# Expert output accumulation: half of the output tiles kept in PSUM across the early-tile groups, with y_added counts and row-job pacing adjusted

A Trainium2 kernel in raw Bass, reviewed for correctness before it was run.

## The reference

~~~python
import math
import jax, jax.numpy as jnp
from jax import lax
import numpy as np
D_MODEL = 1024
BATCH = 1
SEQ = 1024
DEPTH = 1
GLA_HEADS = 4
GLA_DK = 64
GLA_DV = 128
GLA_GATE_RANK = 16
GLA_GATE_TAU = 16.0
GLA_CHUNK = 64
DIFF_HEADS = 4
DIFF_DK = 64
DIFF_DV = 2 * DIFF_DK
ROPE_DIM = DIFF_DK // 4
ROPE_THETA = 500000.0
Q_BLOCK = 128
MIX_WIDTH = GLA_HEADS * GLA_DV + DIFF_HEADS * DIFF_DV
IN_SPLITS = [
    GLA_HEADS * GLA_DK,
    GLA_HEADS * GLA_DK,
    GLA_HEADS * GLA_DV,
    GLA_GATE_RANK,
    GLA_HEADS * GLA_DV,
    2 * DIFF_HEADS * DIFF_DK,
    2 * DIFF_HEADS * DIFF_DK,
    DIFF_HEADS * DIFF_DV,
]
IN_WIDTH = int(sum(IN_SPLITS))
SPLIT_IDX = [int(v) for v in np.cumsum(IN_SPLITS)[:-1]]
PEER_HEADS = 8
PEER_NKEYS = 128
PEER_EXPERTS = PEER_NKEYS * PEER_NKEYS
PEER_QDIM = 256
PEER_TOPK = 16
PEER_TOKEN_BLOCK = 128
RMS_EPS = 1e-6
kernel_name = "hymba_gla_diffattn_peer_block"
def rms_norm(x, g):
    xf = x.astype(jnp.float32)
    y = xf * lax.rsqrt(jnp.mean(xf * xf, axis=-1, keepdims=True) + RMS_EPS)
    return (y * g.astype(jnp.float32)).astype(x.dtype)
def rope_tables(positions):
    inv_freq = ROPE_THETA ** (-jnp.arange(0, ROPE_DIM, 2, dtype=jnp.float32) / ROPE_DIM)
    ang = positions.astype(jnp.float32)[..., None] * inv_freq
    return jnp.cos(ang), jnp.sin(ang)
def partial_rope(t, cos, sin):
    half = ROPE_DIM // 2
    x1 = t[..., :half].astype(jnp.float32)
    x2 = t[..., half:ROPE_DIM].astype(jnp.float32)
    rot = jnp.concatenate([x1 * cos - x2 * sin, x2 * cos + x1 * sin], axis=-1).astype(t.dtype)
    return jnp.concatenate([rot, t[..., ROPE_DIM:]], axis=-1)
def gla_chunked(q, k, v, log_a):
    B, H, S, dk = q.shape
    dv = v.shape[-1]
    n = S // GLA_CHUNK
    f32 = jnp.float32
    q = q.astype(f32).reshape(B, H, n, GLA_CHUNK, dk)
    k = k.astype(f32).reshape(B, H, n, GLA_CHUNK, dk)
    v = v.astype(f32).reshape(B, H, n, GLA_CHUNK, dv)
    b = jnp.cumsum(log_a.astype(f32).reshape(B, H, n, GLA_CHUNK, dk), axis=-2)
    b_end = b[..., -1:, :]
    q_t = q * jnp.exp(b)
    k_t = k * jnp.exp(-b)
    causal = jnp.tril(jnp.ones((GLA_CHUNK, GLA_CHUNK), dtype=bool))
    att = jnp.where(causal, jnp.einsum('bhncd,bhnsd->bhncs', q_t, k_t), 0.0)
    o_intra = jnp.einsum('bhncs,bhnsv->bhncv', att, v)
    chunk_kv = jnp.einsum('bhncd,bhncv->bhndv', k * jnp.exp(b_end - b), v)
    decay_end = jnp.exp(b_end[..., 0, :])
    def step(state, inp):
        dec, kv = inp
        return dec[..., None] * state + kv, state
    init = jnp.zeros((B, H, dk, dv), f32)
    _, states = lax.scan(step, init, (jnp.moveaxis(decay_end, 2, 0), jnp.moveaxis(chunk_kv, 2, 0)))
    states = jnp.moveaxis(states, 0, 2)
    o_inter = jnp.einsum('bhncd,bhndv->bhncv', q_t, states)
    return (o_intra + o_inter).reshape(B, H, S, dv)
def gla_mixer(gq, gk, gv, ga, gr, w_gate, b_gate, g_out):
    B, S, _ = gq.shape
    to_heads = lambda t, d: t.reshape(B, S, GLA_HEADS, d).transpose(0, 2, 1, 3)
    q = to_heads(gq, GLA_DK) * (GLA_DK ** -0.5)
    k = to_heads(gk, GLA_DK)
    v = to_heads(gv, GLA_DV)
    log_a = jax.nn.log_sigmoid((ga @ w_gate + b_gate).astype(jnp.float32)) / GLA_GATE_TAU
    log_a = to_heads(log_a, GLA_DK)
    o = gla_chunked(q, k, v, log_a).astype(gv.dtype)
    o = rms_norm(o, g_out).transpose(0, 2, 1, 3).reshape(B, S, GLA_HEADS * GLA_DV)
    return o * jax.nn.silu(gr)
def diff_mixer(dq, dk, dv, cos, sin, g_q, g_k, lq1, lk1, lq2, lk2, g_sub, lambda_init):
    B, S, _ = dq.shape
    q = dq.reshape(B, S, DIFF_HEADS, 2, DIFF_DK).transpose(0, 2, 3, 1, 4)
    k = dk.reshape(B, S, DIFF_HEADS, 2, DIFF_DK).transpose(0, 2, 3, 1, 4)
    v = dv.reshape(B, S, DIFF_HEADS, DIFF_DV).transpose(0, 2, 1, 3)
    c = cos[:, None, None]
    s_ = sin[:, None, None]
    q = partial_rope(rms_norm(q, g_q), c, s_)
    k = partial_rope(rms_norm(k, g_k), c, s_)
    lam = (jnp.exp(jnp.sum(lq1.astype(jnp.float32) * lk1.astype(jnp.float32)))
           - jnp.exp(jnp.sum(lq2.astype(jnp.float32) * lk2.astype(jnp.float32))) + lambda_init)
    scale = DIFF_DK ** -0.5
    nb = S // Q_BLOCK
    qb = jnp.moveaxis(q.reshape(B, DIFF_HEADS, 2, nb, Q_BLOCK, DIFF_DK), 3, 0)
    kidx = jnp.arange(S)
    def block(args):
        qblk, i = args
        sc = jnp.einsum('bhmqd,bhmkd->bhmqk', qblk, k).astype(jnp.float32) * scale
        qidx = i * Q_BLOCK + jnp.arange(Q_BLOCK)
        sc = jnp.where(kidx[None, :] <= qidx[:, None], sc, -jnp.inf)
        p = jax.nn.softmax(sc, axis=-1)
        a = p[:, :, 0] - lam * p[:, :, 1]
        return jnp.einsum('bhqk,bhkv->bhqv', a.astype(v.dtype), v)
    o = lax.map(block, (qb, jnp.arange(nb)))
    o = jnp.moveaxis(o, 0, 2).reshape(B, DIFF_HEADS, S, DIFF_DV)
    o = rms_norm(o, g_sub) * (1.0 - lambda_init)
    return o.transpose(0, 2, 1, 3).reshape(B, S, DIFF_HEADS * DIFF_DV)
def peer_mixer(x2, w_q, sub_keys, u, v):
    B, S, D = x2.shape
    T = B * S
    xt = x2.reshape(T, D)
    q = (xt @ w_q).reshape(T, PEER_HEADS, 2, PEER_QDIM // 2)
    s = jnp.einsum('thpd,hpkd->thpk', q, sub_keys).astype(jnp.float32)
    s_top, i_top = lax.top_k(s, PEER_TOPK)
    cand_s = (s_top[:, :, 0, :, None] + s_top[:, :, 1, None, :]).reshape(T, PEER_HEADS, PEER_TOPK * PEER_TOPK)
    cand_i = (i_top[:, :, 0, :, None] * PEER_NKEYS + i_top[:, :, 1, None, :]).reshape(T, PEER_HEADS, PEER_TOPK * PEER_TOPK)
    best_s, best_pos = lax.top_k(cand_s, PEER_TOPK)
    idx = jnp.take_along_axis(cand_i, best_pos, axis=-1)
    g = jax.nn.softmax(best_s, axis=-1).astype(x2.dtype)
    nblk = T // PEER_TOKEN_BLOCK
    E = PEER_HEADS * PEER_TOPK
    xb = xt.reshape(nblk, PEER_TOKEN_BLOCK, D)
    ib = idx.reshape(nblk, PEER_TOKEN_BLOCK, E)
    gb = g.reshape(nblk, PEER_TOKEN_BLOCK, E)
    def block(args):
        xc, ic, gc = args
        h = jnp.einsum('td,ted->te', xc, jnp.take(u, ic, axis=0))
        a = jax.nn.gelu(h, approximate=False) * gc
        return jnp.einsum('te,ted->td', a, jnp.take(v, ic, axis=0))
    return lax.map(block, (xb, ib, gb)).reshape(B, S, D)
def setup_inputs(seed: int = 0) -> dict:
    key = jax.random.key(seed)
    ks = jax.random.split(key, 24)
    f32 = jnp.float32
    L, D = DEPTH, D_MODEL
    nrm = lambda k, shape, sc: jax.random.normal(k, shape, f32) * sc
    x = jax.random.normal(ks[0], (BATCH, SEQ, D), f32)
    offsets = jax.random.randint(ks[1], (BATCH, 1), 0, 4096, dtype=jnp.int32)
    positions = (jnp.arange(SEQ, dtype=jnp.int32)[None, :] + offsets).astype(jnp.int32)
    return {
        "x": x,
        "positions": positions,
        "g_mix": 1.0 + nrm(ks[2], (L, D), 0.1),
        "w_in": nrm(ks[3], (L, D, IN_WIDTH), D ** -0.5),
        "w_gla_gate": nrm(ks[4], (L, GLA_GATE_RANK, GLA_HEADS * GLA_DK), GLA_GATE_RANK ** -0.5),
        "b_gla_gate": nrm(ks[5], (L, GLA_HEADS * GLA_DK), 0.1),
        "g_gla_out": 1.0 + nrm(ks[6], (L, GLA_DV), 0.1),
        "g_q": 1.0 + nrm(ks[7], (L, DIFF_DK), 0.1),
        "g_k": 1.0 + nrm(ks[8], (L, DIFF_DK), 0.1),
        "lambda_q1": nrm(ks[9], (L, DIFF_DK), 0.1),
        "lambda_k1": nrm(ks[10], (L, DIFF_DK), 0.1),
        "lambda_q2": nrm(ks[11], (L, DIFF_DK), 0.1),
        "lambda_k2": nrm(ks[12], (L, DIFF_DK), 0.1),
        "g_diff_sub": 1.0 + nrm(ks[13], (L, DIFF_DV), 0.1),
        "w_out": nrm(ks[14], (L, MIX_WIDTH, D), MIX_WIDTH ** -0.5),
        "g_ffn": 1.0 + nrm(ks[15], (L, D), 0.1),
        "w_peer_q": nrm(ks[16], (L, D, PEER_HEADS * PEER_QDIM), D ** -0.5),
        "peer_sub_keys": nrm(ks[17], (L, PEER_HEADS, 2, PEER_NKEYS, PEER_QDIM // 2), (PEER_QDIM // 2) ** -0.5),
        "peer_u": nrm(ks[18], (L, PEER_EXPERTS, D), D ** -0.5),
        "peer_v": nrm(ks[19], (L, PEER_EXPERTS, D), 0.5),
    }
def reference(x, positions, g_mix, w_in, w_gla_gate, b_gla_gate, g_gla_out, g_q, g_k,
              lambda_q1, lambda_k1, lambda_q2, lambda_k2, g_diff_sub, w_out, g_ffn,
              w_peer_q, peer_sub_keys, peer_u, peer_v):
    cos, sin = rope_tables(positions)
    h = x
    for l in range(DEPTH):
        lambda_init = 0.8 - 0.6 * math.exp(-0.3 * l)
        xn = rms_norm(h, g_mix[l])
        proj = xn @ w_in[l]
        gq, gk, gv, ga, gr, dq, dk, dv = jnp.split(proj, SPLIT_IDX, axis=-1)
        o_gla = gla_mixer(gq, gk, gv, ga, gr, w_gla_gate[l], b_gla_gate[l], g_gla_out[l])
        o_diff = diff_mixer(dq, dk, dv, cos, sin, g_q[l], g_k[l], lambda_q1[l], lambda_k1[l],
                            lambda_q2[l], lambda_k2[l], g_diff_sub[l], lambda_init)
        h = h + jnp.concatenate([o_gla, o_diff], axis=-1) @ w_out[l]
        h = h + peer_mixer(rms_norm(h, g_ffn[l]), w_peer_q[l], peer_sub_keys[l], peer_u[l], peer_v[l])
    return h
_drawn_inputs = setup_inputs
def setup_inputs(seed=0):
    import zlib
    import numpy as np
    out = dict(_drawn_inputs(seed))
    spreads = {}
    factors = {'lambda_q1': 2.794, 'lambda_k1': 5.286}
    for name, (base, spread) in spreads.items():
        noise = np.random.default_rng([zlib.crc32(name.encode()), seed]).standard_normal(out[name].shape)
        drawn = base * np.exp(spread * noise) if base else spread * noise
        out[name] = __import__('jax').numpy.asarray(drawn.astype(out[name].dtype))
    for name, factor in factors.items():
        out[name] = (out[name] * factor).astype(out[name].dtype)
    return out
~~~

## The kernel before

This version passed the check below.

Parts that the change does not touch are left out, as marked.

~~~python
import itertools
from contextlib import ExitStack
import numpy as np
import concourse.bass as bass
from concourse import mybir
F32 = mybir.dt.float32
F16 = mybir.dt.float16
BF16 = mybir.dt.bfloat16
I32 = mybir.dt.int32
U32 = mybir.dt.uint32
ALU = mybir.AluOpType
ACT = mybir.ActivationFunctionType
AX = mybir.AxisListType
P = 128
SEQ = 1024
D = 1024
KT = D // P
NT = SEQ // P
HALF = 512
GLA_H, GLA_DK, GLA_DV, GLA_RANK, GLA_TAU, CHUNK = 4, 64, 128, 16, 16.0, 64
DIFF_H, DIFF_DK, DIFF_DV = 4, 64, 128
ROPE = DIFF_DK // 4
HROPE = ROPE // 2
ROPE_THETA = 500000.0
LAMBDA_INIT = 0.8 - 0.6 * float(np.exp(-0.3 * 0))
EPS = 1e-6
PEER_H, NKEYS, QDIM, TOPK = 8, 128, 256, 16
PICKS = PEER_H * TOPK
NS = 2
ND = NT - NS
DSEQ = ND * P
DHALF = DSEQ // 2
HT = NT - 1
HID = DSEQ - P
HHALF = HID // 2
HAT = DSEQ - P
S_ACT = 16.0
S_W = 64.0
UNSCALE = 1.0 / (S_ACT * S_W)
BASE = 64
# ... lines 41 to 53 left out
class Space:
    def __init__(self, nc, ctx, tag):
        self.nc, self.ctx, self.tag = nc, ctx, tag
    def sb(self, name, shape, dt=F32, side=None):
        return self.ctx.enter_context(self.nc.sbuf_tensor(f"{self.tag}_{name}", shape, dt, side=side))
    def ps(self, name, shape, dt=F32):
        return self.ctx.enter_context(self.nc.psum_tensor(f"{self.tag}_{name}", shape, dt))
    def sem(self, name):
        return self.nc.alloc_semaphore(f"{self.tag}_{name}")
# ... lines 63 to 65 left out
class Constants:
# ... lines 67 to 161 left out
    def finish(self, dve):
# ... lines 163 to 165 left out
        c.link(nc.vector.scalar_tensor_tensor(T.neg_lam[:], self.lame[:, 1:2], -LAMBDA_INIT, self.lame[:, 0:1],
                                              ALU.add, ALU.subtract))
def split_mm(pe, out, a_hi, a_lo, b_hi, b_lo, first, last):
    pe.matmul(out, a_hi, b_hi, start=first, stop=False)
    pe.matmul(out, a_hi, b_lo, start=False, stop=False)
    return pe.matmul(out, a_lo, b_hi, start=False, stop=last)
COLS = [("qk", 0, 512), ("ga", 1024, GLA_RANK), ("gv", 512, 512), ("gr", 1040, 512), ("dq", 1552, 512),
        ("dk", 2064, 512), ("dv", 2576, 512)]
GA_T = SEQ // 4
XR = 4
NCH = SEQ // CHUNK
# ... lines 177 to 180 left out
TURN_KEYS, STATES = -5, -4
SCORES, MASKS, OUTPUTS, COPIES, NORMS, TURNS_O, HALVES = 1, 2, 3, 4, 5, 6, 7
# ... lines 183 to 185 left out
def project_in(nc, io, T):
    KVR = 4
    with ExitStack() as ctx:
        S = Space(nc, ctx, "a")
# ... lines 190 to 256 left out
        PIECES = KT // 2
# ... lines 258 to 615 left out
        def _(pe):
# ... lines 617 to 644 left out
            def scores(t):
# ... lines 646 to 655 left out
                last.then_inc(att_done, 1)
            def outputs(t):
                pe.wait_ge(masked, t + 1)
                if t:
# ... lines 660 to 740 left out
NU = NT * DIFF_H
UNITS = [(b, h) for b in range(NT) for h in range(DIFF_H)]
FIRST_STEP, LAST_STEP = -DIFF_H, NU + DIFF_H
def tile_at(step, first):
    b, off = divmod(step - first, DIFF_H)
    return [b] if off == 0 and 0 <= b < NT else []
def unit_at(step, ahead):
    return [step + ahead] if 0 <= step + ahead < NU else []
QK, QK_LOW = -DIFF_H, -DIFF_H + 1
SUM, TURN, TURN_LOW = DIFF_H + 1, DIFF_H + 2, DIFF_H + 3
# ... lines 751 to 758 left out
def diff_attention(nc, io, T):
    SCALE = DIFF_DK ** -0.5
    with ExitStack() as ctx:
        S = Space(nc, ctx, "d")
# ... lines 763 to 832 left out
        def _(pe):
# ... lines 834 to 848 left out
            def scores(u, m):
# ... lines 850 to 856 left out
                for k0 in range(0, keys, HALF):
                    k1 = min(keys, k0 + HALF)
                    toks = slice(b * P, (b + 1) * P)
                    split_mm(pe, sc[:, k0:k1], q_hi[r, h, toks], q_lo[r, h, toks], k_hi[r, h, k0:k1],
                             k_lo[r, h, k0:k1], True, k1 < keys)
                pe.matmul(sc[:, b * P:keys], ident[:], causal[:], start=False, stop=True).then_inc(scored[m], 1)
            def turn_probs(u, n):
                b, h = UNITS[u]
# ... lines 865 to 1010 left out
def project_out(nc, io, T):
    with ExitStack() as ctx:
        S = Space(nc, ctx, "o")
# ... lines 1014 to 1121 left out
S_U = 64.0
EARLY_R = 2
EARLY_S = 4
EARLY_RING = 2
ROWS = 5
HELD_JOBS = 38
SPREAD_JOBS = 0
BLOCK = 64
NBLOCK = DSEQ // BLOCK
TB = 32
NTB = DSEQ // TB
HEAD_TILES = (2, 3, 2, 3, 3, 2, 3, 6)
N_RETRIEVE = sum(HEAD_TILES)
N_EARLY = N_RETRIEVE + EARLY_S * NBLOCK
class EarlyTiles:
    def __init__(self, nc, io, T, S, ring, first, count):
        self.nc, self.T, self.ring = nc, T, ring
        rows = io.peer_u[0, first * P:(first + count) * P, :]
# ... lines 1140 to 1163 left out
    def prime_gpsimd(self, pool):
        pool.sem_inc(self.u_lo_done, BASE)
    def load(self, sp, c, b, again=True):
        if again:
            sp.wait_ge(self.u_turned, (c - 1) * self.ring + b + 1)
        sp.dma_start(self.u_in[b][:], self.u_rows[c, b]).then_inc(self.u_loaded[b], 16)
    def keep(self, queue, c, b):
        queue.wait_ge(self.gelu_done, BASE + 2 * (c * self.ring + b) + 2)
        queue.dma_start(self.kept_rows[c, b], self.gel[b][:]).then_inc(self.kept[b], 16)
    def all_kept(self, sp, count):
# ... lines 1174 to 1181 left out
    def split(self, act, c, b):
        n = c * self.ring + b
        act.wait_ge(self.u_turned, n + 1)
        act.wait_ge(self.hid_done, BASE + 2 * (n - self.ring) + 2)
        self.nc.scalar.activation(self.u_hi[b][:], self.u_ps[:], ACT.Copy, scale=S_U).then_inc(self.u_hi_done, 1)
        act.wait_ge(self.u_lo_done, BASE + n)
        self.nc.scalar.activation(self.u_all[:], self.u_ps[:], ACT.Copy, scale=S_U).then_inc(self.u_all_done, 1)
    def low(self, pool, c, b):
        n = c * self.ring + b
        pool.wait_ge(self.u_hi_done, n + 1)
        pool.wait_ge(self.u_all_done, BASE + n + 1)
        self.nc.gpsimd.tensor_tensor(self.u_lo[b][:], self.u_all[:], self.u_hi[b][:],
                                     ALU.subtract).then_inc(self.u_lo_done, 1)
    def hidden(self, pe, c, b, half):
        n = c * self.ring + b
        if half == 0:
            pe.wait_ge(self.u_lo_done, BASE + n + 1)
        pe.wait_ge(self.gelu_done, BASE + 2 * (n - 1) + half + 1)
        toks = slice(NS * P + half * HHALF, NS * P + (half + 1) * HHALF)
        for k in range(KT):
# ... lines 1202 to 1204 left out
    def gelu(self, act, c, b, half):
# ... lines 1206 to 1209 left out
        self.nc.scalar.activation(self.gel[b][:, half * HHALF:(half + 1) * HHALF], self.hid[half], ACT.Gelu,
                                  scale=1.0 / (S_U * S_ACT)).then_inc(self.gelu_done, 1)
NSET = 2 * PEER_H
PAIRINGS = ((0, 1, 16), (1, 3, 8), (4, 4, 4), (8, 8, 1))
NCAND = sum(n * width for _, n, width in PAIRINGS)
FLOOR = -3.0e38
def retrieve(nc, io, T):
    with ExitStack() as ctx:
        S = Space(nc, ctx, "r")
        E = EarlyTiles(nc, io, T, S, EARLY_R, 0, N_RETRIEVE)
# ... lines 1220 to 1277 left out
        PAIRS_OF = {h: range((h - 2) * 4, (h - 1) * 4) for h in range(2, PEER_H - 1)}
# ... lines 1279 to 1302 left out
        def _(pe):
            E.prime_tensor(pe)
            def queries(h, slot, first=False, sets=(0, 1)):
                pe.wait_ge(w_lo_done, h + 1)
                for m, half in ((m, half) for m in sets for half in range(2)):
# ... lines 1308 to 1356 left out
        def _(act):
# ... lines 1358 to 1363 left out
            def queries_out(h, sets=(0, 1)):
                for m, half in ((m, half) for m in sets for half in range(2)):
                    r = 2 * m + half
                    act.wait_ge(q_done, 4 * h + r + 1)
                    nc.scalar.activation(q_t[:, m, half * HALF:(half + 1) * HALF],
                                         bank[r][:].rearrange("p a b -> p (a b)"), ACT.Copy,
                                         scale=UNSCALE).then_inc(q_out, 1)
            def scores_out(h, first=False, sets=(0, 1)):
                if not first:
                    act.wait_ge(s_used, h)
# ... lines 1374 to 1474 left out
        def _(dve):
# ... lines 1476 to 1505 left out
            def index_sum(h, n):
                dve.wait_ge(matched, 2 * h + n + 1)
                nc.vector.tensor_reduce(picked[n][:, :, h * TOPK:(h + 1) * TOPK],
                                        match[:, n].rearrange("p a (t k) -> p t k a", t=NT), AX.X,
                                        ALU.add).then_inc(index_done, 1)
            def index_held(first, last):
                dve.wait_ge(index_done, last // TOPK * 2)
                nc.vector.scalar_tensor_tensor(T.h_index[:, first:last], picked[0][:, HT, first:last], float(NKEYS),
                                               picked[1][:, HT, first:last], ALU.mult, ALU.add).then_inc(held_index, 1)
            def totals(h):
                dve.wait_ge(weighted, h + 1)
# ... lines 1517 to 1582 left out
BANK_T = 4
S_G = 1024.0
def spread_weights(nc, io, T):
    RING = 4
    STEPS = BLOCK // BANK_T
    with ExitStack() as ctx:
        S = Space(nc, ctx, "e")
        E = EarlyTiles(nc, io, T, S, EARLY_RING, N_RETRIEVE, EARLY_S * NBLOCK)
# ... lines 1591 to 1605 left out
        F = T.first
# ... lines 1607 to 1619 left out
        HBLOCK = HAT // BLOCK - 1
        UJOBS = PICKS - HELD_JOBS
        JOB_STEPS = HBLOCK * STEPS + 2
        HALVES = {(r * STEPS + 1) // (2 * EARLY_S): (r // 2, r % 2) for r in range(2 * EARLY_S)}
        @block.vector
        def _(dve):
# ... lines 1626 to 1645 left out
            ALL = NBLOCK * STEPS
# ... lines 1647 to 1670 left out
        def _(pe):
            E.prime_tensor(pe)
            pe.sem_inc(spread, BASE)
            def turn_held(blk):
                pe.wait_ge(h_a_done, 1)
                pe.wait_ge(E.u_all_done, BASE + (blk + 1) * EARLY_S)
                pe.transpose(E.u_ps[:, 0, :], T.h_hid[:], T.ident[:]).then_inc(h_turned, 1)
                pe.wait_ge(h_out, 1)
            def step(blk, last, held=False):
                for s in range(STEPS):
                    n, r = blk * STEPS + s, s % RING
# ... lines 1682 to 1703 left out
            def turn(b):
                for k in range(KT):
                    last = pe.transpose(E.u_ps[:, k, :], F.u_in[b][:, k * P:(k + 1) * P], T.ident[:])
                last.then_inc(next_turned, 1)
            pe.wait_ge(next_loaded, 32)
            turn(0)
            pe.wait_ge(next_lo, 1)
            turn(1)
            pe.wait_ge(E.gelu_done, BASE + 2 * EARLY_S * NBLOCK)
            for half in range(2):
                toks = slice(NS * P + half * HHALF, NS * P + (half + 1) * HHALF)
                for k in range(KT):
                    last = split_mm(pe, E.hid[half], F.u_hi[0][:, k, :], F.u_lo[0][:, k, :], T.act_hi[:, k, toks],
                                    T.act_lo[:, k, toks], k == 0, k == KT - 1)
                last.then_inc(next_hidden, 1)
        @block.scalar
        def _(act):
# ... lines 1721 to 1727 left out
            def held_out():
                act.wait_ge(h_turned, 1)
                nc.scalar.activation(w_t[:, HAT:], E.u_ps[:, 0, :], ACT.Copy, scale=S_A).then_inc(h_out, 1)
            def step(blk, last, held=False):
                for s in range(STEPS):
                    n, r = blk * STEPS + s, s % RING
# ... lines 1734 to 1737 left out
                    nc.scalar.activation(stage[slot][:, :, at:at + BANK_T],
                                         tab[r][:].rearrange("p t i -> p i t"), ACT.Copy).then_inc(out, 1)
                    if held and s == 3:
                        gelu_held()
                    if s in HALVES:
                        b, half = HALVES[s]
                        if half == 0 and b + 1 < EARLY_S:
                            E.split(act, *ring_at(blk, b + 1))
                        elif half == 0 and not last:
                            if held:
                                held_out()
                            E.split(act, *ring_at(blk + 1, 0))
                        E.gelu(act, *ring_at(blk, b), half)
            E.split(act, 0, 0)
            with act.Fori(0, HBLOCK) as blk:
                step(blk, False)
            step(HBLOCK, False, held=True)
            for blk in range(HBLOCK + 1, NBLOCK):
                step(blk, blk == NBLOCK - 1)
            for b in range(2):
                act.wait_ge(next_turned, b + 1)
                nc.scalar.activation(F.u_hi[b][:], E.u_ps[:], ACT.Copy, scale=S_U).then_inc(next_hi, 1)
            for half in range(2):
                act.wait_ge(next_hidden, half + 1)
                nc.scalar.activation(F.gel[0][:, half * HHALF:(half + 1) * HHALF], E.hid[half], ACT.Gelu,
                                     scale=1.0 / (S_U * S_ACT))
        @block.gpsimd
        def _(pool):
            E.prime_gpsimd(pool)
            def fetch(q):
                if q >= ROWS:
                    pool.wait_ge(row_used, q - ROWS + 1)
                nc.gpsimd.indirect_dma_start(
                    out=F.rows[q % ROWS][:], out_offset=None, in_=io.peer_u[0],
                    in_offset=bass.IndirectOffsetOnAxis(ap=T.h_index[:, HELD_JOBS + q:HELD_JOBS + q + 1] if q < UJOBS
                                                        else T.row_index[:, 0, q - UJOBS:q - UJOBS + 1],
                                                        axis=0)).then_inc(row_loaded[q % ROWS], 16)
            assert UJOBS % ROWS == 0
            JOB_TILES = JOB_STEPS * EARLY_S // STEPS
            fetched = 0
            for n in range(EARLY_S * NBLOCK):
                upto = min(UJOBS + ROWS, UJOBS * n // JOB_TILES + ROWS)
                for q in range(fetched, upto):
                    fetch(q)
# ... lines 1782 to 1786 left out
        def _(sp):
            def step(blk, last):
                for b in range(EARLY_S):
                    if b + EARLY_RING + 1 < EARLY_S or not last:
                        E.load(sp, *ring_at(blk, b + EARLY_RING + 1))
                    E.keep(sp, *ring_at(blk, b))
# ... lines 1793 to 1797 left out
            for b in range(EARLY_RING):
                E.load(sp, 0, b, again=False)
            E.load(sp, *ring_at(0, EARLY_RING))
            for b in range(2):
                rows = slice((N_EARLY + b) * P, (N_EARLY + b + 1) * P)
                sp.dma_start(F.u_in[b][:], io.peer_u[0, rows, :]).then_inc(next_loaded, 16)
            with sp.Fori(0, NBLOCK - 1) as blk:
                step(blk, False)
            step(NBLOCK - 1, True)
            for b in range(2):
                rows = slice((N_EARLY + 2 + b) * P, (N_EARLY + 3 + b) * P)
                sp.wait_ge(next_turned, b + 1)
                sp.dma_start(F.u_in[b][:], io.peer_u[0, rows, :]).then_inc(next_loaded, 16)
            for slot in range(2):
                sp.wait_ge(stored[slot], BASE + 16 * NBLOCK)
            sp.wait_ge(next_loaded, 64)
            E.all_kept(sp, EARLY_S * NBLOCK)
S_A = 64.0
GROUP = 4
NE = NKEYS
def experts(nc, io, T):
    LOOP = 2 * GROUP
    LATE = (NE - N_EARLY) // LOOP
    TURNS = NE // LOOP
    with ExitStack() as ctx:
        S = Space(nc, ctx, "f")
        v_in = [S.sb(f"v_in{b}", [P, D]) for b in range(2)]
        g_in = [S.sb(f"g_in{b}", [P, NTB, GROUP * TB]) for b in range(2)]
        u_in, u_hi, u_lo = T.first.u_in, T.first.u_hi, T.first.u_lo
        gel = [T.first.gel[0], S.sb("gel1", [P, DSEQ])]
        a_hi = [[S.sb(f"a_hi{g}{j}", [P, DSEQ], F16) for j in range(GROUP)] for g in range(2)]
        a_lo = [[S.sb(f"a_lo{g}{j}", [P, DSEQ], F16) for j in range(GROUP)] for g in range(2)]
        v_hi = [[S.sb(f"v_hi{g}{j}", [P, D], F16) for j in range(GROUP)] for g in range(2)]
        v_lo = [[S.sb(f"v_lo{g}{j}", [P, D], F16) for j in range(GROUP)] for g in range(2)]
        rows, row_hid = T.first.rows, T.row_hid
        row_a = S.sb("row_a", [P, NS, PICKS])
        u_ps = S.ps("u_ps", [P, KT, P])
        hid = [S.ps(f"hid{b}", [P, 2, HALF])[:, :, 0:HHALF] for b in range(2)]
        y = [S.ps(f"y{b}", [P, HALF]) for b in range(2)]
        v_loaded = [S.sem(f"v_loaded{b}") for b in range(2)]
        g_loaded = [S.sem(f"g_loaded{b}") for b in range(2)]
        u_loaded = [S.sem(f"u_loaded{b}") for b in range(2)]
        gel_loaded = [S.sem(f"gel_loaded{b}") for b in range(2)]
        u_turned = S.sem("u_turned")
        u_hi_done = S.sem("u_hi_done")
        u_lo_done = S.sem("u_lo_done")
        hid_done = S.sem("hid_done")
        gelu_done = S.sem("gelu_done")
        stored = S.sem("stored")
        y_done = S.sem("y_done")
        v_hi_done = S.sem("v_hi_done")
        a_hi_done = S.sem("a_hi_done")
        held_done = S.sem("held_done")
        a_done = S.sem("a_done")
        a_lo_done = S.sem("a_lo_done")
        y_added = S.sem("y_added")
        v_lo_done = S.sem("v_lo_done")
        row_loaded = [S.sem(f"row_loaded{b}") for b in range(ROWS)]
        row_used = S.sem("row_used")
        row_gelu = S.sem("row_gelu")
        row_a_done = S.sem("row_a_done")
        block = ctx.enter_context(nc.Block())
        YB = ND * (D // HALF)
        YS = YB // GROUP
        y_place = [(k // 2, k % 2) for k in range(YB)]
        UROWS = NS * PICKS
        JOBS = 2 * UROWS
        EARLY_FROM = LATE * LOOP
        LATE_JOBS = JOBS - SPREAD_JOBS - 2 * N_EARLY
        def jobs_before(n):
            late, early = min(n, EARLY_FROM), max(n - EARLY_FROM, 0)
            return min(JOBS, SPREAD_JOBS + LATE_JOBS * max(late - GROUP, 0) // (EARLY_FROM - GROUP) + 2 * early)
        def place(q):
            return q % UROWS // PICKS, q % PICKS
        @block.sync
        def _(sp):
            u_v = io.peer_u[0, N_EARLY * P:NE * P, :].rearrange("(c m p) d -> c m p d", m=LOOP, p=P)
            kept_v = T.kept.rearrange("(c m p) t -> c m p t", m=LOOP, p=P)
            out_v = io.out[0].rearrange("(t p) d -> p t d", p=P)
            def step(c, view, early=False, first=False):
                at, count = (0, N_EARLY) if early else (N_EARLY, NE - N_EARLY)
                v_v = io.peer_v[0, at * P:(at + count) * P, :].rearrange("(c m p) d -> c m p d", m=LOOP, p=P)
                g_v = T.dense[:, :, at * TB:(at + count) * TB].rearrange("b j (c g r) -> c g j b r", g=2,
                                                                              r=GROUP * TB)
                def load_g(g, n):
                    sp.wait_ge(a_done, BASE + n - GROUP)
                    sp.wait_ge(held_done, BASE + n - GROUP)
                    sp.dma_start(g_in[g][:], g_v[view, g]).then_inc(g_loaded[g], 16)
                def load_u(n, m):
                    sp.wait_ge(u_turned, BASE + n - 1)
                    sp.dma_start(u_in[m % 2][:], u_v[view, m]).then_inc(u_loaded[m % 2], 16)
                for m in range(LOOP):
                    n = c * LOOP + m
                    if m % GROUP == 0:
                        load_g(m // GROUP, n)
                    if early:
                        sp.wait_ge(a_lo_done, BASE + n - 1)
                        sp.dma_start(gel[m % 2][:, 0:HID], kept_v[view, m]).then_inc(gel_loaded[m % 2], 16)
                    elif first and 2 <= m < LOOP - 2:
                        load_u(n + 2, m + 2)
                    elif not first:
                        load_u(n, m)
                    sp.wait_ge(v_lo_done, BASE + n - 1)
                    sp.dma_start(v_in[m % 2][:], v_v[view, m]).then_inc(v_loaded[m % 2], 16)
            for b in range(2):
                sp.sem_inc(u_loaded[b], 32)
            step(0, 0, first=True)
            with sp.Fori(1, LATE) as c:
                step(c, c)
            with sp.Fori(0, TURNS - LATE) as e:
                step(e + LATE, e, early=True)
            for t in range(NT):
                if t < NS:
                    sp.wait_ge(row_used, UROWS - SPREAD_JOBS + PICKS * (t + 1))
                else:
                    sp.wait_ge(y_added, BASE + YB * (NE // GROUP - 1) + 2 * (t - NS) + 2)
                sp.dma_start(out_v[:, t, :], T.h[:, t, :]).then_inc(stored, 16)
            sp.wait_ge(stored, 16 * NT)
        @block.tensor
        def _(pe):
            pe.sem_inc(u_turned, BASE + 2)
            pe.sem_inc(hid_done, BASE + 1)
            pe.sem_inc(y_done, BASE)
            def turn(n, m):
                pe.wait_ge(u_loaded[m % 2], n * 8 + (16 - 8 * (m % 2)))
                pe.wait_ge(u_lo_done, BASE + n)
                for k in range(KT):
                    last = pe.transpose(u_ps[:, k, :], u_in[m % 2][:, k * P:(k + 1) * P], T.ident[:])
                last.then_inc(u_turned, 1)
            def hidden(n, m, between=None):
                pe.wait_ge(u_lo_done, BASE + n + 1)
                pe.wait_ge(gelu_done, BASE + n - 1)
                for half in range(2):
                    if half and between is not None:
                        turn(between, between)
                    toks = slice(NS * P + half * HHALF, NS * P + (half + 1) * HHALF)
                    for k in range(KT):
                        last = split_mm(pe, hid[m % 2][:, half, :], u_hi[m % 2][:, k, :], u_lo[m % 2][:, k, :],
                                        T.act_hi[:, k, toks], T.act_lo[:, k, toks], k == 0, k == KT - 1)
                last.then_inc(hid_done, 1)
            def outputs(group_n, g, part):
                if part == 0:
                    pe.wait_ge(a_lo_done, BASE + GROUP * (group_n + 1))
                    pe.wait_ge(v_lo_done, BASE + GROUP * (group_n + 1))
                for k in range(part * YS, (part + 1) * YS):
                    t, half = y_place[k]
                    pe.wait_ge(y_added, BASE + YB * group_n + k - 1)
                    for j in range(GROUP):
                        toks, cols = slice(t * P, (t + 1) * P), slice(half * HALF, (half + 1) * HALF)
                        last = split_mm(pe, y[k % 2][:], a_hi[g][j][:, toks], a_lo[g][j][:, toks],
                                        v_hi[g][j][:, cols], v_lo[g][j][:, cols], j == 0, j == GROUP - 1)
                    last.then_inc(y_done, 1)
            def step(c, m, y_too=True, u_too=True, early=False):
                n = c * LOOP + m
                if u_too and not early:
                    turn(n + 1, m + 1)
                if not early:
                    hidden(n, m)
                if y_too:
                    outputs(2 * c + m // GROUP - 1, (m // GROUP + 1) % 2, m % GROUP)
            hidden(1, 1, between=2)
            for m in range(2, LOOP):
                step(0, m, y_too=m >= GROUP)
            with pe.Fori(1, LATE - 1) as c:
                for m in range(LOOP):
                    step(c, m)
            for m in range(LOOP):
                step(LATE - 1, m, u_too=m < LOOP - 1)
            with pe.Fori(LATE, TURNS) as c:
                for m in range(LOOP):
                    step(c, m, early=True)
            for part in range(GROUP):
                outputs(NE // GROUP - 1, 1, part)
        @block.scalar
        def _(act):
            act.sem_inc(gelu_done, BASE + 1)
            act.sem_inc(u_hi_done, BASE + 2)
            act.sem_inc(v_hi_done, BASE)
            act.sem_inc(a_hi_done, BASE)
            act.sem_inc(held_done, BASE)
            def hi_u(n, m):
                act.wait_ge(u_turned, BASE + n + 1)
                act.wait_ge(hid_done, BASE + n - 1)
                nc.scalar.activation(u_hi[m % 2][:], u_ps[:], ACT.Copy, scale=S_U).then_inc(u_hi_done, 1)
            def hi_v(n):
                m = n % LOOP
                act.wait_ge(v_loaded[m % 2], 16 * (n // 2 + 1))
                nc.scalar.activation(v_hi[m // GROUP][m % GROUP][:], v_in[m % 2][:], ACT.Copy).then_inc(v_hi_done, 1)
            def gelu(n):
                m = n % LOOP
                act.wait_ge(hid_done, BASE + n + 1)
                act.wait_ge(a_lo_done, BASE + n - 1)
                nc.scalar.activation(gel[m % 2][:, 0:HID].rearrange("p (a t) -> p a t", a=2), hid[m % 2], ACT.Gelu,
                                     scale=1.0 / (S_U * S_ACT)).then_inc(gelu_done, 1)
            def held(n):
                m = n % LOOP
                g, j = m // GROUP, m % GROUP
                act.wait_ge(g_loaded[g], n // LOOP * 16 + 16)
                act.wait_ge(a_lo_done, BASE + n - 1)
                nc.scalar.activation(gel[m % 2][:, HID:].rearrange("p (b t) -> p b t", t=TB),
                                     g_in[g][:].rearrange("p b (i t) -> p b i t", t=TB)[:, HID // TB:, j, :],
                                     ACT.Copy).then_inc(held_done, 1)
            def hi_a(n):
                m = n % LOOP
                act.wait_ge(held_done, BASE + n + 1)
                act.wait_ge(a_done, BASE + n + 1)
                nc.scalar.activation(a_hi[m // GROUP][m % GROUP][:], gel[m % 2][:], ACT.Copy).then_inc(a_hi_done, 1)
            def step(n):
                m = n % LOOP
                g, j = m // GROUP, m % GROUP
                early = n >= EARLY_FROM
                if 2 < n < EARLY_FROM - 1:
                    hi_u(n + 1, m + 1)
                if j == 0 and n >= LOOP:
                    act.wait_ge(y_done, BASE + YB * (n // GROUP - 1))
                if n > 2:
                    hi_v(n)
                if not early:
                    gelu(n)
                held(n)
                hi_a(n)
            hi_u(2, 2)
# ... lines 2020 to 2023 left out
            hi_v(2)
            held(0)
            hi_a(0)
            held(1)
            hi_a(1)
            for n in range(2, NE):
                for i in range(NS):
                    if jobs_before(n - 1) < PICKS * (i + 1) <= jobs_before(n):
                        act.wait_ge(row_used, PICKS * (i + 1) - SPREAD_JOBS)
                        nc.scalar.activation(row_hid[:, i, :], row_hid[:, i, :], ACT.Gelu).then_inc(row_gelu, 1)
                step(n)
        @block.gpsimd
        def _(pool):
            pool.sem_inc(v_lo_done, BASE)
            def fetch(q):
                table = io.peer_u[0] if q < UROWS else io.peer_v[0]
                tile, pick = place(q)
                pool.wait_ge(row_used, q - SPREAD_JOBS - ROWS + 1)
                nc.gpsimd.indirect_dma_start(
                    out=rows[q % ROWS][:], out_offset=None, in_=table,
                    in_offset=bass.IndirectOffsetOnAxis(ap=T.row_index[:, tile, pick:pick + 1], axis=0)).then_inc(
                        row_loaded[q % ROWS], 16)
            for n in range(NE):
                m = n % LOOP
                g, j = m // GROUP, m % GROUP
                pool.wait_ge(v_hi_done, BASE + n + 1)
                nc.gpsimd.tensor_tensor(v_lo[g][j][:], v_in[m % 2][:], v_hi[g][j][:],
                                        ALU.subtract).then_inc(v_lo_done, 1)
                for q in range(jobs_before(n) + ROWS, min(JOBS, jobs_before(n + 1) + ROWS)):
                    fetch(q)
        @block.vector
        def _(dve):
            dve.sem_inc(u_lo_done, BASE + 2)
            dve.sem_inc(a_done, BASE)
            dve.sem_inc(a_lo_done, BASE)
            dve.sem_inc(y_added, BASE)
            def lo_u(n, m):
                dve.wait_ge(u_hi_done, BASE + n + 1)
                nc.vector.scalar_tensor_tensor(u_lo[m % 2][:], u_ps[:], S_U, u_hi[m % 2][:], ALU.mult,
                                               ALU.subtract).then_inc(u_lo_done, 1)
            def add_y(group_n, k):
                t, half = y_place[k]
                cols = slice(half * HALF, (half + 1) * HALF)
                dve.wait_ge(y_done, BASE + YB * group_n + k + 1)
                dve.wait_ge(y_added, BASE + YB * (group_n - 1) + k + 1)
                nc.vector.scalar_tensor_tensor(T.h[:, NS + t, cols], y[k % 2][:], 1.0 / S_A, T.h[:, NS + t, cols],
                                               ALU.mult, ALU.add).then_inc(y_added, 1)
            def row_job(q):
                tile, pick = place(q)
                row = rows[q % ROWS][:]
                if q >= SPREAD_JOBS + ROWS:
                    dve.wait_ge(row_loaded[q % ROWS], 16 * ((q - SPREAD_JOBS) // ROWS))
                if q < UROWS:
                    nc.vector.scalar_tensor_tensor(row, row, 1.0, T.xs[:, tile, :], ALU.mult, ALU.mult,
                                                   accum_out=row_hid[:, tile, pick:pick + 1]).then_inc(row_used, 1)
                    return
                if pick == 0:
                    dve.wait_ge(row_gelu, tile + 1)
                    nc.vector.tensor_tensor(row_a[:, tile, :], row_hid[:, tile, :], T.row_weight[:, tile, :],
                                            ALU.mult).then_inc(row_a_done, 1)
                    dve.wait_ge(row_a_done, tile + 1)
                else:
                    dve.wait_ge(row_used, q - SPREAD_JOBS)
                nc.vector.scalar_tensor_tensor(T.h[:, tile, :], row, row_a[:, tile, pick:pick + 1], T.h[:, tile, :],
                                               ALU.mult, ALU.add).then_inc(row_used, 1)
            def step(n):
                m = n % LOOP
                g, j = m // GROUP, m % GROUP
                early = n >= EARLY_FROM
                jobs = iter(range(jobs_before(n), jobs_before(n + 1)))
                def row_jobs(count):
                    for q in itertools.islice(jobs, count):
                        row_job(q)
                if 2 < n < EARLY_FROM - 1:
                    lo_u(n + 1, m + 1)
                if not early:
                    row_jobs(4)
                if j == 0:
                    dve.wait_ge(g_loaded[g], n // LOOP * 16 + 16)
                if early:
                    dve.wait_ge(gel_loaded[m % 2], 16 * ((n - EARLY_FROM) // 2 + 1))
                else:
                    dve.wait_ge(gelu_done, BASE + n + 1)
                b = gel[m % 2][:, 0:HID].rearrange("p (b t) -> p b t", t=TB)
                nc.vector.scalar_tensor_tensor(
                    b, b, S_A / S_G, g_in[g][:].rearrange("p b (i t) -> p b i t", t=TB)[:, 0:HID // TB, j, :], ALU.mult,
                    ALU.mult).then_inc(a_done, 1)
                y_too = n >= GROUP
                if y_too:
                    add_y(n // GROUP - 1, j * YS)
                row_jobs(1)
                dve.wait_ge(a_hi_done, BASE + n + 1)
                nc.vector.tensor_tensor(a_lo[g][j][:], gel[m % 2][:], a_hi[g][j][:], ALU.subtract).then_inc(a_lo_done, 1)
                for k in range(j * YS + 1, (j + 1) * YS):
                    if y_too:
                        add_y(n // GROUP - 1, k)
                    row_jobs(1)
                row_jobs(2)
            lo_u(2, 2)
            lo_u(3, 3)
            for n in range(NE):
                step(n)
            for k in range(YB):
                add_y(NE // GROUP - 1, k)
def allocate_constants(S):
    T = Names()
# ... lines 2130 to 2138 left out
    T.act_lo = S.sb("act_lo", [P, KT, SEQ], F16)
    return T
def allocate_diff(S, T):
    T.causal = S.sb("causal", [P, P])
# ... lines 2143 to 2157 left out
def stage(nc, program, io, T):
    with nc.cleanup_on_exit():
        program(nc, io, T)
def allocate_gr(S, T):
# ... lines 2162 to 2165 left out
def allocate_first(S):
    F = Names()
# ... lines 2168 to 2170 left out
    F.gel = [S.sb("gel0", [P, DSEQ], side="right")]
    F.row_hid = S.sb("row_hid", [P, NS, PICKS], side="right")
    F.rows = [S.sb(f"rows{b}", [P, D], side="right") for b in range(ROWS)]
    return F
def hybrid_block(nc, io):
    dense = nc.dram_tensor("dense_weights", [NTB, NKEYS, NKEYS * TB], F32, kind="Internal").ap()
    kept = nc.dram_tensor("early_tiles", [N_EARLY * NKEYS, HID], F32, kind="Internal").ap()
    with ExitStack() as whole, ExitStack() as peer, ExitStack() as out:
        T = allocate_constants(Space(nc, whole, "p"))
        T.dense, T.kept = dense, kept
        allocate_gr(Space(nc, peer, "x"), T)
        with ExitStack() as diff:
            allocate_diff(Space(nc, diff, "p"), T)
            with ExitStack() as gla:
                allocate_gla(Space(nc, gla, "p"), T)
                stage(nc, project_in, io, T)
            T.w_out = Space(nc, out, "x").sb("w_out", [P, KT, D], side="right")
            stage(nc, diff_attention, io, T)
        S = Space(nc, whole, "p")
        T.h = S.sb("h", [P, NT, D])
        T.xs = S.sb("xs", [P, NS, D])
        T.row_index = S.sb("row_index", [P, NS, PICKS], U32)
        T.row_weight = S.sb("row_weight", [P, NS, PICKS])
        with ExitStack() as picks:
            S = Space(nc, picks, "p")
# ... lines 2196 to 2209 left out
_INS = ["x", "positions", "g_mix", "w_in", "w_gla_gate", "b_gla_gate", "g_gla_out", "g_q", "g_k", "lambda_q1",
        "lambda_k1", "lambda_q2", "lambda_k2", "g_diff_sub", "w_out", "g_ffn", "w_peer_q", "peer_sub_keys", "peer_u",
        "peer_v"]
def kernel(**inputs):
# ... lines 2214 to 2219 left out
    for name in _INS:
        a = _np.ascontiguousarray(inputs[name])
        arrays[f"in_{name}"] = a
        io.__dict__[name] = nc.dram_tensor(f"in_{name}", a.shape, _mybir.dt.from_np(a.dtype),
                                           kind="ExternalInput").ap()
    io.out = nc.dram_tensor("out", (1, SEQ, D), F32, kind="ExternalOutput").ap()
# ... lines 2226 to 2229 left out
~~~

## The change

Once the last hidden tile has been computed, the six PSUM banks of `u_ps` and `hid` stand idle for the remaining 72 expert tiles. The change gives them to the second-half output columns of the six dense token tiles, which then accumulate in PSUM from group 13 to group 31 and are added to `T.h` once at the end. The first-half columns still rotate through the two `y` banks and are added in every group. This halves the VectorE evacuation work in the early phase, and the freed time goes to more row jobs per early step (5/2 instead of 2).

~~~diff
--- before.py
+++ after.py
@@ -1831,9 +1831,10 @@
         v_lo = [[S.sb(f"v_lo{g}{j}", [P, D], F16) for j in range(GROUP)] for g in range(2)]
         rows, row_hid = T.first.rows, T.row_hid
         row_a = S.sb("row_a", [P, NS, PICKS])
         u_ps = S.ps("u_ps", [P, KT, P])
-        hid = [S.ps(f"hid{b}", [P, 2, HALF])[:, :, 0:HHALF] for b in range(2)]
+        hid_banks = [S.ps(f"hid{b}", [P, 2, HALF]) for b in range(2)]
+        hid = [banks[:, :, 0:HHALF] for banks in hid_banks]
         y = [S.ps(f"y{b}", [P, HALF]) for b in range(2)]
         v_loaded = [S.sem(f"v_loaded{b}") for b in range(2)]
         g_loaded = [S.sem(f"g_loaded{b}") for b in range(2)]
         u_loaded = [S.sem(f"u_loaded{b}") for b in range(2)]
@@ -1859,15 +1860,25 @@
         block = ctx.enter_context(nc.Block())
         YB = ND * (D // HALF)
         YS = YB // GROUP
         y_place = [(k // 2, k % 2) for k in range(YB)]
+        RESIDENT = LATE * LOOP // GROUP - 1
+        LAST = NE // GROUP - 1
+        resident = [u_ps[:].rearrange("p k c -> p (k c)")[:, h * HALF:(h + 1) * HALF] for h in range(2)] + [
+            hid_banks[b][:, h, :] for b in range(2) for h in range(2)]
+        def y_bank(k, stay):
+            if not stay:
+                return y[k % 2][:]
+            return resident[k // 2] if k % 2 else y[k // 2 % 2][:]
+        def added(group_n, k):
+            return YB * RESIDENT + YB // 2 * (group_n - RESIDENT) + (k + 1) // 2
         UROWS = NS * PICKS
         JOBS = 2 * UROWS
         EARLY_FROM = LATE * LOOP
-        LATE_JOBS = JOBS - SPREAD_JOBS - 2 * N_EARLY
+        LATE_JOBS = JOBS - SPREAD_JOBS - 5 * N_EARLY // 2
         def jobs_before(n):
             late, early = min(n, EARLY_FROM), max(n - EARLY_FROM, 0)
-            return min(JOBS, SPREAD_JOBS + LATE_JOBS * max(late - GROUP, 0) // (EARLY_FROM - GROUP) + 2 * early)
+            return min(JOBS, SPREAD_JOBS + LATE_JOBS * max(late - GROUP, 0) // (EARLY_FROM - GROUP) + 5 * early // 2)
         def place(q):
             return q % UROWS // PICKS, q % PICKS
         @block.sync
         def _(sp):
@@ -1909,9 +1920,9 @@
             for t in range(NT):
                 if t < NS:
                     sp.wait_ge(row_used, UROWS - SPREAD_JOBS + PICKS * (t + 1))
                 else:
-                    sp.wait_ge(y_added, BASE + YB * (NE // GROUP - 1) + 2 * (t - NS) + 2)
+                    sp.wait_ge(y_added, BASE + added(LAST, 0) + 2 * (t - NS) + 2)
                 sp.dma_start(out_v[:, t, :], T.h[:, t, :]).then_inc(stored, 16)
             sp.wait_ge(stored, 16 * NT)
         @block.tensor
         def _(pe):
@@ -1934,41 +1945,51 @@
                     for k in range(KT):
                         last = split_mm(pe, hid[m % 2][:, half, :], u_hi[m % 2][:, k, :], u_lo[m % 2][:, k, :],
                                         T.act_hi[:, k, toks], T.act_lo[:, k, toks], k == 0, k == KT - 1)
                 last.then_inc(hid_done, 1)
-            def outputs(group_n, g, part):
+            def outputs(group_n, g, part, stay=False, start=True, stop=False):
                 if part == 0:
                     pe.wait_ge(a_lo_done, BASE + GROUP * (group_n + 1))
                     pe.wait_ge(v_lo_done, BASE + GROUP * (group_n + 1))
                 for k in range(part * YS, (part + 1) * YS):
                     t, half = y_place[k]
-                    pe.wait_ge(y_added, BASE + YB * group_n + k - 1)
+                    held = stay and k % 2 == 1
+                    if not stay:
+                        pe.wait_ge(y_added, BASE + YB * group_n + k - 1)
+                    elif not held:
+                        pe.wait_ge(y_added, BASE + added(group_n, k) - 1)
+                    elif start and k == 1:
+                        pe.wait_ge(gelu_done, BASE + EARLY_FROM)
+                        pe.wait_ge(u_lo_done, BASE + EARLY_FROM)
                     for j in range(GROUP):
                         toks, cols = slice(t * P, (t + 1) * P), slice(half * HALF, (half + 1) * HALF)
-                        last = split_mm(pe, y[k % 2][:], a_hi[g][j][:, toks], a_lo[g][j][:, toks],
-                                        v_hi[g][j][:, cols], v_lo[g][j][:, cols], j == 0, j == GROUP - 1)
+                        last = split_mm(pe, y_bank(k, stay), a_hi[g][j][:, toks], a_lo[g][j][:, toks],
+                                        v_hi[g][j][:, cols], v_lo[g][j][:, cols], j == 0 and (start or not held),
+                                        j == GROUP - 1 and (stop or not held))
                     last.then_inc(y_done, 1)
-            def step(c, m, y_too=True, u_too=True, early=False):
+            def step(c, m, y_too=True, u_too=True, early=False, first=False):
                 n = c * LOOP + m
                 if u_too and not early:
                     turn(n + 1, m + 1)
                 if not early:
                     hidden(n, m)
                 if y_too:
-                    outputs(2 * c + m // GROUP - 1, (m // GROUP + 1) % 2, m % GROUP)
+                    outputs(2 * c + m // GROUP - 1, (m // GROUP + 1) % 2, m % GROUP, stay=early, start=first or not early)
             hidden(1, 1, between=2)
             for m in range(2, LOOP):
                 step(0, m, y_too=m >= GROUP)
             with pe.Fori(1, LATE - 1) as c:
                 for m in range(LOOP):
                     step(c, m)
             for m in range(LOOP):
                 step(LATE - 1, m, u_too=m < LOOP - 1)
-            with pe.Fori(LATE, TURNS) as c:
+            for m in range(LOOP):
+                step(LATE, m, early=True, first=m < GROUP)
+            with pe.Fori(LATE + 1, TURNS) as c:
                 for m in range(LOOP):
                     step(c, m, early=True)
             for part in range(GROUP):
-                outputs(NE // GROUP - 1, 1, part)
+                outputs(LAST, 1, part, stay=True, start=False, stop=True)
         @block.scalar
         def _(act):
             act.sem_inc(gelu_done, BASE + 1)
             act.sem_inc(u_hi_done, BASE + 2)
@@ -2063,11 +2084,17 @@
                                                ALU.subtract).then_inc(u_lo_done, 1)
             def add_y(group_n, k):
                 t, half = y_place[k]
                 cols = slice(half * HALF, (half + 1) * HALF)
+                stay = group_n >= RESIDENT
+                if stay and k % 2 and group_n < LAST:
+                    return
                 dve.wait_ge(y_done, BASE + YB * group_n + k + 1)
-                dve.wait_ge(y_added, BASE + YB * (group_n - 1) + k + 1)
-                nc.vector.scalar_tensor_tensor(T.h[:, NS + t, cols], y[k % 2][:], 1.0 / S_A, T.h[:, NS + t, cols],
+                if group_n <= RESIDENT or k % 2:
+                    dve.wait_ge(y_added, BASE + YB * (min(group_n, RESIDENT) - 1) + k + 1)
+                else:
+                    dve.wait_ge(y_added, BASE + added(group_n - 1, k) + 1)
+                nc.vector.scalar_tensor_tensor(T.h[:, NS + t, cols], y_bank(k, stay), 1.0 / S_A, T.h[:, NS + t, cols],
                                                ALU.mult, ALU.add).then_inc(y_added, 1)
             def row_job(q):
                 tile, pick = place(q)
                 row = rows[q % ROWS][:]
~~~

## The check

The check is the build for the chip, then a run in the instruction-level simulator with its race detector on. The run must end, and the outputs must be finite and agree with the reference within bounds. The ways it can end:

A. it passes
B. a data race: two accesses to the same memory (SBUF, PSUM or DRAM) that nothing orders, a PSUM bank conflict among them
C. a semaphore race: a wait that different increments can meet, or an increment or clear that is not ordered with a wait and can change what the wait sees
D. deadlock or hang: instructions wait on each other for ever, whether the build finds the cycle, the simulator stops, or the run times out
E. NaN or inf turns up in an output or on the way
F. wrong values: finite, but they differ from the reference by more than the check allows
G. a read of memory that was never written or still holds another tile's data, or an access out of bounds
H. the build refuses the kernel: no space, an operand or instruction that the hardware rules do not allow, or a check of the builder such as low-precision accumulation
I. the chip stops the program with an error

## The review, before the run

Numbers used throughout: N_EARLY = 72, LATE = 7, EARLY_FROM = 56, TURNS = 16, YB = 12, YS = 3, RESIDENT = 13, LAST = 31.

**Bank layout.** `u_ps` is 1024 fp32, so two banks; `hid_banks` are four; `y` is two. All eight are used. The slices in `resident` are one whole bank each. Safe.

**Taking over u_ps and hid.** Before the first held matmul, the PE waits `gelu_done, BASE + EARLY_FROM` and `u_lo_done, BASE + EARLY_FROM`.
- gelu(55) brings `gelu_done` to BASE+56.
- `u_lo_done` starts at BASE+2, and lo_u(2) to lo_u(55) add 54, so it also reaches BASE+56.
- lo_u(55) itself waited for hi_u(55), so both readers of `u_ps` are finished.
- Transposes and hidden matmuls are earlier on the PE. Safe, and reachable.

**Accumulation flags.** Group 13 is unrolled with `first=m < GROUP`, so each held bank gets one start. Groups 14 to 31 pass start=False for held k, and only group 31 passes stop. No other matmul touches those banks, so the written bits survive. The PSUM page of the Trainium skill says a start clears only its own bank. Both halves use the same S_A scale, so the numerics hold.

**Loop trips.** The unrolled c=7 gives groups 13 and 14, `Fori(LATE + 1, TURNS)` gives 15 to 30, and the tail gives 31. `y_done` still rises by 12 per group, so the ACT and DVE waits on it are unchanged.

**y_added, groups 13 to 30.** The DVE adds only even k, six per group.
- The `y` bank is `y[k // 2 % 2]`, so its previous user is two adds back, and `added(group_n, k) - 1` is exactly right.
- At the 12→13 boundary, k=0 waits for 155, which is (12,10) on y0. k=2 waits for 156, which is (12,11) on y1. Safe.

**y_added, group 31.** This is the place that deserves the least trust. In `add_y` the skip requires `group_n < LAST`, so group 31 performs all twelve adds in order k = 0, 1, 2, … The count above BASE beforehand is 156 + 6·18 = 264, and add k brings it to 265 + k. The output store agrees, using `added(LAST, 0) + 2 * (t - NS) + 2`.

The PE's wait does not agree. `pe.wait_ge(y_added, BASE + added(group_n, k) - 1)` still counts one increment per pair in this group:
- k=4 into y0: waits for 265, needs add 0 = 265. Good.
- k=6 into y1: waits for 266, needs add 2 = 267. Count 266 is reached by add 1, which reads a resident bank.
- k=8 into y0: waits for 267, needs add 4 = 269.
- k=10 into y1: waits for 268, needs add 6 = 271.

Thus the k=6 matmul may overwrite y1 while the DVE has not finished, or even begun, reading k=2 from it. Nothing else orders them: the `a_lo_done` and `v_lo_done` waits are only at part 0, and held k=5 and k=7 wait for nothing. This is a PE write against a DVE read in one bank.

In time, the PE spends three 12-matmul outputs between finishing k=2 and starting k=6, so the DVE would usually be ahead and the values probably correct. A detector that credits a wait only with the increment reaching its value reports the pair.

**DVE read-modify-write of T.h.** Even k above group 13 waits `added(group_n - 1, k) + 1`. Odd k in group 31 waits for group 12's add, 12·12 + k + 1. Both are correct.

**Reuse of a_hi, v_hi, a_lo and v_lo.** The DVE passes add_y(G−1, 0), which is even and never skipped, before a_lo of group G. ACT still waits on `y_done`. Safe.

**Row jobs.** LATE_JOBS = 332, and 332 + 180 = 512, so the total matches. There are at most 7 per late step against 9 slots and at most 3 per early step against 5. Fetches stay five ahead, and `row_gelu` comes in time. No deadlock was found.

**Build.** Operands keep their shapes and dtypes, and the register expressions use forms already present.

Chances: A 13%, B 78%, C 3%, D 1%, E 0.5%, F 2%, G 1%, H 1%, I 0.5%.
Forecast: B.

## The result

The version failed with a data race.

~~~text
PsumBankConflict: PSUM bank conflict (core 0): PE WRITE(f_y1) and the earlier DVE READ(f_y1) both use PSUM bank 7, partitions 0-31, and nothing orders them: the earlier instruction is DVE instruction #3752 and engine PE is only synchronized with DVE instructions through #3751. Two engines may not access one 2048-byte PSUM bank within the same 32-partition quadrant at the same time, reads included and whether or not their bytes overlap (here partitions 0-127 on DVE and 0-127 on PE): the bank is one single-ported RAM per partition and the hardware does not arbitrate. On trn2 the NEFF runs to completion and NRT reports TRAINIUM_NC_ERROR_TYPE_PSUM_COLLISION (NRT_EXEC_COMPLETED_WITH_ERR, code 1004), a colliding read can return corrupted data and a colliding Activation or DVE write is mostly dropped; measured for every pairing of a PE write, an Activation read or write and a DVE read or write in one block, clean across quadrants and across banks. Order the two with a semaphore wait, or put them on different banks. (neuron-cc's scheduler fences such pairs, in a pass concourse does not run; Tile serializes the accesses to each PSUM bank.)
Prior Instruction I-24997 : DVE TensorScalarPtr wait:S[f_y_added]>=324 out=[dt.float32@p_h_set+3072:[[8192, 128], [1, 512]]] in=[dt.float32@f_y1_set:[[512, 128], [1, 512]], 0.015625, dt.float32@p_h_set+3072:[[8192, 128], [1, 512]]] op0=AluOpType.mult reverse0=False op1=AluOpType.add reverse1=False apply_transpose=False is_tensor_scalar_addr=False is_scalar_tensor_tensor=True is_tensor_tensor_scan=False negate_second_output=False  update:S[f_y_added]++1
Current Instruction I-18507 :  PE Matmult wait:S[f_y_added]>=330 out=[dt.float32@f_y1_set:[[512, 128], [1, 512]]] in=[dt.float16@f_v_hi10_set:[[1024, 128], [1, 512]], dt.float16@f_a_hi10_set+384:[[768, 128], [1, 128]]] start_tensor_calc=True stop_tensor_calc=False tile_size=(128, 128) tile_position=(0, 0) 
~~~

## The repair

A later version passed the same check. Against the failing version:

~~~diff
--- before.py
+++ after.py
@@ -1949,18 +1949,20 @@
             def outputs(group_n, g, part, stay=False, start=True, stop=False):
                 if part == 0:
                     pe.wait_ge(a_lo_done, BASE + GROUP * (group_n + 1))
                     pe.wait_ge(v_lo_done, BASE + GROUP * (group_n + 1))
                 for k in range(part * YS, (part + 1) * YS):
                     t, half = y_place[k]
                     held = stay and k % 2 == 1
                     if not stay:
                         pe.wait_ge(y_added, BASE + YB * group_n + k - 1)
+                    elif stop and k >= 4:
+                        pe.wait_ge(y_added, BASE + added(LAST, 0) + k - 3)
                     elif not held:
                         pe.wait_ge(y_added, BASE + added(group_n, k) - 1)
                     elif start and k == 1:
                         pe.wait_ge(gelu_done, BASE + EARLY_FROM)
                         pe.wait_ge(u_lo_done, BASE + EARLY_FROM)
                     for j in range(GROUP):
                         toks, cols = slice(t * P, (t + 1) * P), slice(half * HALF, (half + 1) * HALF)
                         last = split_mm(pe, y_bank(k, stay), a_hi[g][j][:, toks], a_lo[g][j][:, toks],
                                         v_hi[g][j][:, cols], v_lo[g][j][:, cols], j == 0 and (start or not held),
~~~

## Why

The fault is a count that is right for groups 13 to 30 and wrong for group 31. In `outputs`, every `k` with `stay` set and not held waits with

`pe.wait_ge(y_added, BASE + added(group_n, k) - 1)`

and `added` charges one increment for each pair of columns: `YB // 2 * (group_n - RESIDENT) + (k + 1) // 2`. That matches VectorE while `add_y` returns early for odd `k`. The early return is guarded by `group_n < LAST`, so in group 31 all twelve adds run, in the order k = 0, 1, 2 and so on, and each increments `y_added`.

With BASE = 64, RESIDENT = 13 and LAST = 31, groups 0 to 12 give 13 · 12 = 156 increments and groups 13 to 30 give 18 · 6 = 108. The count above BASE before group 31's first add is 264. Add 0 makes it 265, add 1 makes it 266 and add 2 makes it 267.

Bank `y[1]` is used by k = 2 and next by k = 6, because `y_bank` picks `y[k // 2 % 2]`. The matmul for k = 6 must therefore wait for 267. It waits for 264 + 3 − 1 = 266, which add 1 reaches by reading a resident bank. Nothing then orders the matmul after add 2.

The message agrees in each number:
- The PE instruction waits for 330 = 64 + 266. Its `a_hi10` offset of 384 is dense token tile t = 3, and its `v_hi10` operand starts at column 0, so it is k = 6. `start_tensor_calc=True` marks it as the first write of the new sum.
- The VectorE instruction waits for 324 = 64 + `added(30, 2)` + 1 and writes `p_h_set+3072`, which is `T.h` tile 3 (NS + 1), first half, so it is k = 2 of group 31.
- PE is "only synchronized with DVE instructions through #3751", and the conflicting one is #3752. The closing loop `for k in range(YB)` issues one add per `k`, so these are adds 1 and 2.

The same wait is short for k = 8 (267, needs 269) and k = 10 (268, needs 271). The tool stopped at k = 6. At k = 4 it is exact (265).

The repair adds `elif stop and k >= 4:` with `pe.wait_ge(y_added, BASE + added(LAST, 0) + k - 3)`. Only the tail call passes `stop=True`, so only group 31 changes. The new values are 265, 267, 269 and 271 for k = 4, 6, 8 and 10, which are the counts after adds 0, 2, 4 and 6: each time the last reader of the bank about to be overwritten.

Only VectorE raises `y_added`, one step per add and in order, so this is a real ordering and not a silenced check. For k = 0 and 2 the old waits, 263 and 264, stay correct: they are reached by (30, 8) on `y[0]` and (30, 10) on `y[1]`.

The branch also catches odd k from 5 to 11, where the resident banks need no such wait. Those waits add nothing to correctness. They cannot deadlock, because each names an add whose matmul lies earlier on PE.

The repair leaves `added`, `add_y`, the row-job pacing and the resident banks as they were. The later version passed with them unchanged. The evidence does not settle whether the two accesses overlapped in time, since the report is about missing order.

## On a chip

It can do harm on a chip: the Trainium skill's PSUM page measures a TensorE write against a VectorE read of one bank and quadrant as `PSUM_COLLISION` (status 1004), with mostly wrong data for the reader. If the k = 6 matmul came first outright, its start would replace the k = 2 sum before it was added, which follows from the code. Whether timing on a chip would bring the two together is not run.

## The review in hindsight

The review was right, in letter and in place. What decided it was to treat group 31 as its own case: it read `group_n < LAST` in the skip, counted all twelve adds from 264, and set each PE wait beside the add it needed. Its line "k=6 into y1: waits for 266, needs add 2 = 267" is the pair in the message, 330 less BASE 64, against the add that follows #3751.

It also closed the escape routes by noting that `a_lo_done` and `v_lo_done` are awaited only at part 0 and that held k = 5 and 7 wait for nothing. It named k = 8 and k = 10 as well, which the repair's formula also corrects.

Its remark that VectorE "would usually be ahead and the values probably correct" is an estimate that no run shown tests. The forecast of a race does not rest on it. No real flaw is visible.

## What to carry to other kernels

When a change makes some iterations signal less often, recount the semaphore for the last iteration separately, because a final flush may signal at the old rate. Unless it waits for every increment that can have landed by then, a wait on a shared counter only names an event if the order and number of increments before it are known: write down which increment reaches the value and which buffer that instruction read. Check every waiter on the counter against the exceptional iteration; here the output store had been adjusted to it and the PE wait had not.
